# A change to a kernel

A Trainium2 kernel in raw Bass. Each change is traced through the code before it is run; then its result is given, and at the end why.

## The inputs

From the reference program:

~~~python
D_MODEL = 2048
BATCH = 1
SEQ = 256
DEPTH = 1
CTX_LEN = 256
GRID_W = 64
N_DIR = 2
MIX_WIDTH = D_MODEL
GLA_HEADS = 4
GLA_WIDTH = MIX_WIDTH // 2
GLA_DV = GLA_WIDTH // GLA_HEADS
GLA_DK = GLA_DV // 2
GLA_LR = 16
GLA_NORMALIZER = 16.0
MLSTM_HEADS = 4
MLSTM_WIDTH = MIX_WIDTH - GLA_WIDTH
MLSTM_DV = MLSTM_WIDTH // MLSTM_HEADS
MLSTM_DK = MLSTM_DV // 2
CHUNK = 64
D_FF = 128 * ((8 * D_MODEL // 3 + 127) // 128)
CONV_K = 3
EPS = 1e-6
PROJ_SIZES = (GLA_HEADS * GLA_DK, GLA_HEADS * GLA_DK, GLA_WIDTH, GLA_WIDTH, GLA_LR,
              MLSTM_HEADS * MLSTM_DK, MLSTM_HEADS * MLSTM_DK, MLSTM_WIDTH, MLSTM_WIDTH,
              N_DIR * 2 * MLSTM_HEADS)
PROJ_WIDTH = sum(PROJ_SIZES)
PROJ_SPLITS = tuple(int(s) for s in np.cumsum(PROJ_SIZES)[:-1])
DEPTH_2 = 2
PLE_DIM = 256
POOL_EXPAND = 2
E_POOL = POOL_EXPAND * D_MODEL
POOL_WINDOWS = (2, 4, 8, 16)
N_POOL_GROUPS = len(POOL_WINDOWS)
G_POOL = E_POOL // N_POOL_GROUPS
N_HEADS = D_MODEL // 128
V_DIM = 128
def setup_inputs(seed=0):
    out = dict(first_inputs(seed))
    for name, value in second_inputs(seed + 1).items():
        if name != "x":
            out[name + "_2"] = value
    return out
def setup_inputs(seed=0):
    import zlib
    import numpy as np
    out = dict(_drawn_inputs(seed))
    spreads = {}
    factors = {'mlstm_g_norm': 3.092,
     'conv_b': 8.0,
     'post_norm_2': 2.855,
     'pool_scale_2': 3.519,
     'mla_q_norm_2': 6.518,
     'mla_kv_norm_2': 4.033,
     'ple_norm_2': 23.098}
    for name, (base, spread) in spreads.items():
        noise = np.random.default_rng([zlib.crc32(name.encode()), seed]).standard_normal(out[name].shape)
        drawn = base * np.exp(spread * noise) if base else spread * noise
        out[name] = __import__('jax').numpy.asarray(drawn.astype(out[name].dtype))
    for name, factor in factors.items():
        out[name] = (out[name] * factor).astype(out[name].dtype)
    return out
~~~

## The kernel

This version passes the check below. Parts that the changes do not touch are left out, as marked.

~~~python
from contextlib import ExitStack
import numpy as np
import concourse.bass as bass
from concourse import mybir
F32 = mybir.dt.float32
F32R = mybir.dt.float32r
I32 = mybir.dt.int32
I8 = mybir.dt.int8
ALU = mybir.AluOpType
ACT = mybir.ActivationFunctionType
AX = mybir.AxisListType.X
P = 128
D = 2048
KD = D // P
T = 256
HEADS = 4
DK, DV = 128, 256
FF = 5504
KF = FF // P
EPS = 1e-6
# ... lines 21 to 23 left out
WINDOWS = (2, 4, 8, 16)
NH = 16
SM_SCALE = (128 + 64) ** -0.5
LEVELS = (128, 64, 32, 16, 8, 4, 2, 1)
BLOCKS = 16
SLOT = BLOCKS * P
RING, PAIR = 4, 2
ROUNDS = (8, 2, 7, 7)
MGROUPS = max(ROUNDS)
# ... lines 33 to 39 stand in the diff
BASE, COUNT, EVAC = {}, {}, {}
_s = _e = 0
for _n, _c, _v in PHASES:
    BASE[_n], COUNT[_n], EVAC[_n] = _s, _c, _e
    _s, _e = _s + _c, _e + _v
SLOTS = _s
MOD_AT = BASE["mix_out"] + 2
def loads_before(s):
    return EARLY if s < MOD_AT else MSLOTS
VEC, _w = {}, 0
# ... lines 50 to 74 stand in the diff
class Steps:
    def __init__(self, eng, sem, base=0):
        self.eng, self.sem, self.base, self.n = eng, sem, base, 0
    def start(self):
        self.eng.wait_ge(self.sem, self.base)
    def done(self, ins):
        ins.then_inc(self.sem, 1)
        self.n += 1
    def wait(self):
        if self.n:
            self.eng.wait_ge(self.sem, self.base + self.n)
def turns(eng, n, tail=0, lead=0):
    q = max((n - tail) // RING, 0)
    if q > lead + 1:
        for j in range(RING * lead):
            yield j // RING, j % RING
        with eng.Fori(lead, q) as i:
            for r in range(RING):
                yield i, r
    else:
        q = 0
    for j in range(RING * q, n):
        yield j // RING, j % RING
def build(nc, A, out):
    with ExitStack() as ctx:
        sems = {}
        def sem(name):
            if name not in sems:
                sems[name] = ctx.enter_context(nc.semaphore(name))
            return sems[name]
        arena0 = (nc.sbuf_base + 63) // 64 * 64
        ctx.enter_context(nc.sbuf_tensor("arena", [P, (nc.sbuf_usable_end - arena0 - 64) // 4], F32))
        def at(name, cols, kb, dt=F32, rows=P):
            return nc.alloc_sbuf_tensor_at(name, [rows, cols], dt, offset=arena0 + int(kb * KB))
        RAW = [at(f"raw{i}", SLOT, 8 * i) for i in range(RING)]
        HI = [at(f"hi{i}", SLOT, 32 + 8 * i, F32R) for i in range(PAIR)]
        LO = [at(f"lo{i}", SLOT, 48 + 8 * i, F32R) for i in range(PAIR)]
        vec = at("vec", NVEC, 64)
        mods = at("mods", 192, 67.5)
        eye = at("eye", P, 68.25)
        ones = at("ones", P, 68.75)
        ssq = at("ssq", T, 69.25)
        rs = at("rs", T, 70.25)
# ... lines 118 to 120 left out
        wk = lambda name, cols, kb, dt=F32, rows=P: at(name, cols, W0 + kb, dt, rows)
# ... lines 122 to 168 left out
        R = wk("R", KD * T, 134)
        tmpx = wk("tmpx", T, 118)
        tn = wk("tn", KD * T, 118)
        x2h, x2l = wk("x2h", KD * T, 86, F32R), wk("x2l", KD * T, 102, F32R)
        hh, hl = wk("hh", KF * T, 0, F32R), wk("hl", KF * T, 43, F32R)
# ... lines 174 to 178 left out
        UPW = 16 + T
        xph, xpl = wk("xph", KD * T, 96, F32R), wk("xpl", KD * T, 112, F32R)
# ... lines 181 to 183 left out
        up = [wk("up0", UPW, 128), wk("up1", UPW, 129.0625)]
        ws = [wk("ws0", UPW, 130.125), wk("ws1", UPW, 131.1875)]
        pf = wk("pf", T, 132.25)
        gt = [wk("gt0", 2 * T, 128), wk("gt1", 2 * T, 130)]
        O = wk("O", KD * T, 0)
        ot = wk("ot", KD * T, 16)
        pj0 = wk("pj0", KD * T, 32)
# ... lines 191 to 197 stand in the diff
        kpr = wk("kpr", 2 * T, 24)
        kp = wk("kp", 2 * T, 26)
        cs = wk("cs", 2 * T, 28)
        sg2 = wk("sg2", 16 * T, 32)
        lath, latl = wk("lath", 8 * T, 48, F32R), wk("latl", 8 * T, 56, F32R)
        ssqk = wk("ssqk", T, 30)
# ... lines 204 to 225 left out
        PS = [ctx.enter_context(nc.psum_tensor(f"ps{i}", [P, 512], F32)) for i in range(8)]
        raw_loaded = [sem(f"raw_loaded{i}") for i in range(RING)]
        hi_ready, lo_ready = sem("hi_ready"), sem("lo_ready")
        mod_used = sem("mod_used")
        slot_used = sem("slot_used")
        evacuated = sem("evacuated")
        def v(name, j=0, n=1):
            return vec[:, bass.ds(VEC[name] + j, n)] if not isinstance(j, int) else \
                vec[:, VEC[name] + j:VEC[name] + j + n]
        def blk(t, j, n=1):
            return t[:, bass.ds(j * T, n * T)] if not isinstance(j, int) else t[:, j * T:(j + n) * T]
# ... lines 237 to 245 left out
        def _(sp):
# ... lines 247 to 252 left out
            def after_split(q, s, r=None):
                sp.wait_ge(lo_ready, 2 * s + 2)
# ... lines 255 to 276 left out
            sp.dma_start(out, R[:, :]).then_inc(sem("stored"), 16)
            sp.wait_ge(sem("stored"), 16)
        @block.scalar
        def _(act):
            def split(phase, i, r, ahead=2):
                t = where(phase, i, r) + ahead
                if isinstance(t, int) and t >= SLOTS:
                    return
                p = BASE[phase] + r + ahead
                if isinstance(i, int):
                    p += RING * i
                    i = 0
                act.wait_ge(raw_loaded[p % RING], 16 * (i + p // RING + 1 + loads_before(p) // RING))
                if not isinstance(t, int) or t >= 2:
                    act.wait_ge(slot_used, t - 1)
                for h in range(2):
                    c = slice(h * SLOT // 2, (h + 1) * SLOT // 2)
                    act.activation(HI[p % PAIR][:, c], RAW[p % RING][:, c], ACT.Copy).then_inc(hi_ready, 1)
            def round_hi(name, dst, src, quads=4, order=lambda q: q):
                for n in range(quads):
# ... lines 297 to 305 stand in the diff
                    if hi:
                        for b in range(4 * q, 4 * q + 4):
                            ins = act.activation(blk(hi, b), blk(src, b), ACT.Copy, scale=v(gain, b))
                        ins.then_inc(sem("operand_hi"), 1)
                    act.activation(blk(dst, 4 * q, 4), blk(src, 4 * q, 4), ACT.Square).then_inc(sem("squares_ready"), 1)
            def mod_rows(n):
                act.wait_ge(mod_used, MSTART[n + 1])
                act.activation(mrows[n][:, :], PS[7][0:16, :], ACT.Copy).then_inc(sem("mod_rows"), 1)
# ... lines 314 to 316 left out
            for dst, name in ((lvl_words, "lvl"), (rep_sel, "rep_sel"), (sel_if, "sel_if"), (w_lr, "w_lr")):
                act.dma_start(dst[:, :], A[name]).then_inc(sem("tables_loaded"), 16)
# ... lines 319 to 321 left out
            for s in range(2):
                act.activation(sq[s][:, :], blk(xf, KD * s, KD), ACT.Square).then_inc(sem("squares_ready"), 1)
# ... lines 324 to 330 left out
            act.wait_ge(slot_used, BASE["lr"] + 1)
            act.activation(zlr[:, :], PS[0][:, :], ACT.Copy).then_inc(evacuated, 1)
            kview = K[:, :].rearrange("p (s b t) -> p s b t", s=2, b=8)
            for half, scale in ((0, 1.0), (1, DK ** -0.5)):
                for r in range(4):
                    b = 4 * half + r
                    split("key", half, r)
                    act.wait_ge(slot_used, BASE["key"] + b + 1)
                    act.activation(kview[:, :, b, :], PS[b % 2][:, :].rearrange("p (s t) -> p s t", s=2),
                                   ACT.Copy, scale=scale).then_inc(evacuated, 1)
            with act.Fori(0, 2) as i:
                for r in range(8):
                    split("value", 2 * i, r)
                    if r % 4 == 3:
                        act.wait_ge(slot_used, BASE["value"] + 8 * i + r + 1)
                        for tt in range(4):
                            act.activation(V[:, bass.ds(i * 1024 + (tt * 2048 + (r // 4) * 512), 512)],
                                           PS[4 * (r // 4) + tt][:, :], ACT.Copy).then_inc(evacuated, 1)
            for half, scale in ((0, DK ** -0.5), (1, 1.0)):
                for r in range(4):
                    b = 4 * half + r
                    split("query", half, r)
                    act.wait_ge(slot_used, BASE["query"] + b + 1)
                    act.activation(blk(Q, b), PS[b % 2][:, 0:T], ACT.Copy, scale=scale).then_inc(evacuated, 1)
# ... lines 355 to 387 left out
            for g in range(2):
                act.wait_ge(sem("gla_sum"), g + 1)
                act.activation(rgrp[:, g * 512:(g + 1) * 512], PS[4 + g][:, :], ACT.Sqrt, bias=v("eps"),
                               scale=1.0 / DV).then_inc(sem("gla_root"), 1)
# ... lines 392 to 409 left out
            act.dma_start(R[:, :], A["xt"][:, 0:KD * T]).then_inc(sem("R_loaded"), 16)
            for n in range(9):
                h, d = n // 2, n % 2
                if n < 8:
# ... lines 414 to 416 left out
                    for t in range(2, 4):
                        c = t * 64 + 32 * d + h
                        act.activation(W[:, t * T:(t + 1) * T], blk(neg_g, 4 * d + h), ACT.Exp,
                                       bias=gtok[:, c:c + 1]).then_inc(sem("w_ctx"), 1)
                    act.wait_ge(sem("w_arg"), n + 1)
                    act.activation(W[:, 0:2 * T], W[:, 0:2 * T], ACT.Exp).then_inc(sem("w_x"), 1)
                if n >= 2 and d == 0:
                    act.wait_ge(sem("ml_h"), h)
                    act.activation(tmpo[:, :], blk(omix, 2 * h - 2, 2), ACT.Square).then_inc(sem("ml_sq"), 1)
                    act.wait_ge(sem("ml_sum"), h)
                    act.activation(rden[(h - 1) % 2][:, :], PS[7][:, 0:T], ACT.Sqrt, bias=v("eps"),
                                   scale=1.0 / DV).then_inc(sem("ml_root"), 1)
# ... lines 429 to 434 left out
            def ff_silu(j, b):
                act.wait_ge(sem("conv"), 9 * j + 9)
                act.activation(sil[b][:, :], acc[b][:, :], ACT.Silu, bias=v("conv_b", j)).then_inc(sem("ff_silu"), 1)
            def ff_hi(j, b):
                act.wait_ge(sem("ff_made"), j + 1)
                act.activation(blk(hh, j), ht[b][:, :], ACT.Copy).then_inc(sem("ff_hi"), 1)
            for i, r in turns(act, 2 * KF, lead=1):
                split("up", i, r)
                j, b = 2 * i + r // 2, r // 2
                first = isinstance(i, int) and i == 0 and r < 2
                if r % 2 == 0:
# ... lines 446 to 449 left out
                    act.wait_ge(slot_used, where("up", i, r) + 1)
                    if not isinstance(i, int) or i:
                        act.wait_ge(sem("ff_silu"), j - 1)
                    act.activation(pad[b][:, :].rearrange("p (y x) -> p y x", x=66)[:, 1:1 + GRID_H, 1:1 + GRID_W],
                                   PS[r][:, 0:T].rearrange("p (y x) -> p y x", x=GRID_W), ACT.Copy).then_inc(sem("pad_ready"), 1)
                    act.activation(acc[b][:, :], PS[r][:, 0:T], ACT.Copy, scale=v("conv_w", 9 * j + 4)).then_inc(sem("gate_used"), 1)
                elif not first:
# ... lines 457 to 468 stand in the diff
                    u = 2 * i + r // 2
                    if r % 2:
                        act.wait_ge(sem("pool_made"), u + 1)
                        act.activation(blk(ph, u), pf[:, :], ACT.Copy).then_inc(sem("pool_hi"), 1)
                        act.wait_ge(evacuated, EVAC["pool_in"] + (4 * i + (r + 1)))
                        act.activation(blk(sg, u), blk(sg, u), ACT.Silu).then_inc(sem("sg_ready"), 1)
            for i, r in turns(act, 16):
                split("group", i, r)
                s = 4 * i + r
                act.wait_ge(evacuated, EVAC["group"] + s + 1)
                act.activation(blk(y2h, 2 * s, 2), gt[r % 2][:, :], ACT.Copy).then_inc(sem("y2_hi"), 1)
            def p_operand(tag, ptr, pth):
                act.dma_start(ptr[:, :], A["pt"][:, tag * 2 * T:(tag + 1) * 2 * T]).then_inc(sem(f"p{tag}_loaded"), 16)
                act.wait_ge(sem(f"p{tag}_loaded"), 16)
                act.activation(pth[:, :], ptr[:, :], ACT.Copy).then_inc(sem(f"p{tag}_hi"), 1)
            def proj(tag, pj, s):
                split(f"proj{tag}", 0, s)
                act.wait_ge(slot_used, BASE[f"proj{tag}"] + s + 1)
                for b in range(4):
                    ins = act.activation(blk(pj, 8 * s + 2 * b, 2), PS[4 + b][:, :], ACT.Copy)
                ins.then_inc(evacuated, 1)
# ... lines 490 to 495 left out
            def gate(tag, tail=0):
                name = f"plegate{tag}"
                for i, r in turns(act, 16, tail, lead=1):
                    u = 4 * i + r
                    split(name, i, r)
                    act.wait_ge(evacuated, EVAC[name] + u + 1)
                    act.activation(sgt[r % 2][:, :], sgt[r % 2][:, :], ACT.Sigmoid).then_inc(sem(f"gate{tag}_ready"), 1)
# ... lines 503 to 506 left out
            def gated_hi(u):
                act.wait_ge(sem("gate0_used"), u + 2)
                act.activation(blk(xmh, u), blk(R, u), ACT.Copy, scale=v("pre1", u)).then_inc(sem("operand_hi"), 1)
            act.wait_ge(slot_used, BASE["pool_out"])
# ... lines 511 to 513 left out
            for b in range(8):
                act.wait_ge(sem("O_copied"), b + 1)
                c = 2 * ((b + 4) % 8)
                act.activation(blk(ot, c, 2), blk(O, c, 2), ACT.Square).then_inc(sem("squares_ready"), 1)
# ... lines 518 to 523 left out
            act.activation(cs[:, 0:T], ang[1][:, :], ACT.Sin, bias=v("halfpi"), scale=-1.0).then_inc(sem("rope_cs"), 1)
# ... lines 525 to 534 left out
            for s in range(6):
# ... lines 536 to 539 left out
                for b in range(2):
                    dst = blk(qn, 4 * s + 2 * b, 2) if s < 4 else blk(qraw, 2 * b, 2)
# ... lines 542 to 556 left out
            for n in range(NH + 3):
                if n < NH:
# ... lines 559 to 561 left out
                    for t, c in ((0, slice(0, P)), (1, slice(P, 3 * P))):
                        act.activation(p_[n % 3][:, c], s_[n % 2][:, c], ACT.Exp, bias=stat[:, 8 * n + t:8 * n + t + 1],
                                       scale=SM_SCALE, accum_out=stat[:, 8 * n + 2 + t:8 * n + 3 + t]).then_inc(sem("p_exp"), 1)
# ... lines 565 to 582 left out
        def _(dve):
            own = Steps(dve, sem("vector_steps"))
            def split(phase, i, r, ahead=2):
                t = where(phase, i, r) + ahead
                if isinstance(t, int) and t >= SLOTS:
                    return
                p = BASE[phase] + r + ahead
                for h in range(2):
                    c = slice(h * SLOT // 2, (h + 1) * SLOT // 2)
                    dve.wait_ge(hi_ready, 2 * t + h + 1)
                    dve.tensor_tensor(LO[p % PAIR][:, c], RAW[p % RING][:, c], HI[p % PAIR][:, c].bitcast(F32),
                                      ALU.subtract).then_inc(lo_ready, 1)
            def recip(name, dst):
                dve.wait_ge(sem("norm_root"), reached("root", name, 1))
                own.done(dve.reciprocal(dst, dst))
                own.wait()
            def rest(name, q, hi, lo, src, at=None):
                dve.wait_ge(sem("operand_hi"), reached("hi", name, q + 1))
                q = q if at is None else at
                dve.tensor_tensor(blk(lo, 4 * q, 4), blk(src, 4 * q, 4), blk(hi, 4 * q, 4).bitcast(F32),
                                  ALU.subtract).then_inc(sem("operand_rest"), 1)
# ... lines 604 to 623 left out
            def gained_rest(name, q, src, gain, hi, lo):
                dve.wait_ge(sem("operand_hi"), reached("hi", name, q + 1))
                for b in range(4 * q, 4 * q + 4):
                    ins = dve.scalar_tensor_tensor(blk(lo, b), blk(src, b), v(gain, b), blk(hi, b).bitcast(F32),
                                                   ALU.mult, ALU.subtract)
                ins.then_inc(sem("operand_rest"), 1)
            def add_squares(name, src, count=4):
                dve.wait_ge(sem("squares_ready"), reached("squares", name, count))
                dve.tensor_reduce(ssq[:, :], src[:, 0:KD * T].rearrange("p (k t) -> p t k", t=T), AX,
                                  ALU.add).then_inc(sem("ssq_ready"), 1)
# ... lines 634 to 646 left out
                                  ALU.add).then_inc(sem("ssq_ready"), 1)
# ... lines 648 to 691 left out
            for n in range(8):
                step = 1 if n < 4 else -1
                for s, dst in ((0, cumx), (1, cumc)):
                    src = loga[:, n * 512 + s * T:n * 512 + (s + 1) * T][:, ::step]
# ... lines 696 to 763 left out
            own.done(dve.tensor_scalar(ri[:, :], PS[5][0:64, :], v("gate_b", 0)[0:64, :], None, ALU.add))
            own.done(dve.tensor_scalar(rf[:, :], PS[6][0:64, :], v("gate_b", 1)[0:64, :], None, ALU.add))
# ... lines 766 to 791 left out
            for n in range(9):
# ... lines 793 to 808 left out
                if n >= 1:
# ... lines 810 to 821 left out
                    n2 = PS[4 + d][:, :].rearrange("p (a t) -> p a t", t=T)
# ... lines 823 to 845 left out
            for i, r in turns(dve, 16):
# ... lines 847 to 849 left out
                dve.scalar_tensor_tensor(blk(R, u), PS[r % 2][:, 0:T], mods[:, bass.ds(64 + 2 * u, 1)], blk(R, u),
                                         ALU.mult, ALU.add).then_inc(evacuated, 1)
                dve.wait_ge(evacuated, EVAC["mix_out"] + u + 1)
                accumulate(Steps(dve, sem("square_steps"), reached("steps", "n2") + 2 * u), blk(R, u), tmpx)
# ... lines 854 to 858 left out
            def ff_product(j, b):
                dve.wait_ge(sem("ff_silu"), j + 1)
                dve.wait_ge(slot_used, BASE["up"] + 2 * j + 2)
                if not isinstance(j, int) or j >= 2:
                    dve.wait_ge(sem("ff_x"), j - 1)
                dve.tensor_tensor(ht[b][:, :], sil[b][:, :], PS[2 * b + 1][:, 0:T], ALU.mult).then_inc(sem("ff_made"), 1)
            def ff_rest(j, b):
                dve.wait_ge(sem("ff_hi"), j + 1)
                dve.tensor_tensor(blk(hl, j), ht[b][:, :], blk(hh, j).bitcast(F32), ALU.subtract).then_inc(sem("ff_x"), 1)
            TAPS = ((accb, 0), (acc, 1), (accb, 2), (acc, 3), (accb, 6), (acc, 5), (accb, 8), (acc, 7))
            def conv(j, b, steps):
                pv = pad[b][:, :].rearrange("p (y x) -> p y x", x=66)
                for n in steps:
                    if n >= 2:
                        dve.wait_ge(sem("conv"), 9 * j + (n if n == 8 else n - 1))
                    if n == 8:
                        dve.tensor_tensor(acc[b][:, :], acc[b][:, :], accb[b][:, :], ALU.add).then_inc(sem("conv"), 1)
                        continue
                    total, t = TAPS[n]
# ... lines 878 to 880 left out
                    ins = dve.tensor_scalar(a3, window, tap, None, ALU.mult) if n == 0 else \
                        dve.scalar_tensor_tensor(a3, window, tap, a3, ALU.mult, ALU.add)
                    ins.then_inc(sem("conv"), 1)
            for i, r in turns(dve, 2 * KF, lead=1):
                split("up", i, r)
                j, b = 2 * i + r // 2, r // 2
                first = isinstance(i, int) and i == 0 and r < 2
                if r % 2 == 0:
                    if not first:
                        ff_product(j - 1, 1 - b)
                    dve.wait_ge(sem("gate_used"), j + 1)
                    if not isinstance(j, int) or j >= 2:
                        dve.wait_ge(sem("conv"), 9 * j - 9)
                    conv(j, b, range(5))
                else:
                    conv(j, b, range(5, 9))
                    if not first:
# ... lines 898 to 927 stand in the diff
                        if r % 2:
                            dve.wait_ge(slot_used, where("pool_in", i, r) + 1)
                            dve.tensor_tensor(blk(sg, u), PS[r][:, 0:T], rs[:, :], ALU.mult).then_inc(evacuated, 1)
                            dve.wait_ge(sem("pool_hi"), u + 1)
                            dve.tensor_tensor(blk(pl, u), pf[:, :], blk(ph, u).bitcast(F32), ALU.subtract).then_inc(sem("pool_x"), 1)
                            continue
                        buf = up[r // 2]
                        st = Steps(dve, sem("window_steps"), 8 * sum(range(2, g + 2)) + (g + 2) * (u - 8 * g))
                        dve.wait_ge(slot_used, where("pool_in", i, r) + 1)
                        dve.wait_ge(sem("pool_x"), u)
                        dve.tensor_tensor(buf[:, 16:UPW], PS[r][:, 0:T], rs[:, :], ALU.mult).then_inc(evacuated, 1)
                        dve.wait_ge(evacuated, EVAC["pool_in"] + (4 * i + (r + 1)))
                        src = buf
                        for l in range(g + 1):
                            dst, lag = ws[l % 2], 1 << l
                            st.done(dve.tensor_tensor(dst[:, 16:UPW], src[:, 16:UPW], src[:, 16 - lag:UPW - lag], ALU.add))
                            st.wait()
                            src = dst
                        st.done(dve.tensor_tensor(src[:, 16:32], src[:, 16:32], v("corr", 16 * g, 16), ALU.mult))
                        st.wait()
                        dve.scalar_tensor_tensor(pf[:, :], src[:, 16:UPW], 1.0 / WINDOWS[g], buf[:, 16:UPW],
                                                 ALU.mult, ALU.subtract).then_inc(sem("pool_made"), 1)
            dve.wait_ge(sem("sg_ready"), 32)
            for i, r in turns(dve, 16):
                split("group", i, r)
                s = 4 * i + r
                dve.wait_ge(slot_used, where("group", i, r) + 1)
# ... lines 955 to 959 left out
                ins.then_inc(evacuated, 1)
                dve.wait_ge(sem("y2_hi"), s + 1)
                dve.tensor_tensor(blk(y2l, 2 * s, 2), gt[r % 2][:, :], blk(y2h, 2 * s, 2).bitcast(F32),
                                  ALU.subtract).then_inc(sem("y2_x"), 1)
            def p_rest(tag, ptr, pth, ptl):
                dve.wait_ge(sem(f"p{tag}_hi"), 1)
                dve.tensor_tensor(ptl[:, :], ptr[:, :], pth[:, :].bitcast(F32), ALU.subtract).then_inc(sem(f"p{tag}_x"), 1)
            def after_block(tag, squares, xh_, xl_):
                split(f"proj{tag}", 0, 0)
                recip(f"post{tag}", rs[:, :])
                for q in range(5):
                    if q < 4:
                        for b in range(4 * q, 4 * q + 4):
                            own.done(dve.scalar_tensor_tensor(blk(O, b), blk(O, b), v(f"post{tag}", b), rs[:, :], ALU.mult, ALU.mult))
                        own.wait()
                        dve.tensor_tensor(blk(R, 4 * q, 4), blk(R, 4 * q, 4), blk(O, 4 * q, 4), ALU.add).then_inc(sem("part_ready"), 1)
# ... lines 976 to 992 left out
                    dve.wait_ge(sem("operand_hi"), reached("hi", "m", 1) + u)
                    dve.scalar_tensor_tensor(blk(xml, u), blk(R, u), v("pre1", u), blk(xmh, u).bitcast(F32),
                                             ALU.mult, ALU.subtract).then_inc(sem("operand_rest"), 1)
# ... lines 996 to 1021 left out
            own.done(dve.tensor_scalar(ang[0][:, :], ang[2][:, :], v("invf"), None, ALU.mult))
# ... lines 1023 to 1047 left out
            for j in range(26):
                split("mla_in", j // 4, j % 4)
                dst = blk(ql, j) if j < 8 else blk(kpr, j - 8) if j < 10 else blk(sg2, j - 10)
# ... lines 1051 to 1065 left out
            dve.wait_ge(sem("operand_rest"), reached("x", "lat", 2))
# ... lines 1067 to 1078 left out
            for n in range(NH + 4):
# ... lines 1080 to 1091 left out
                if 1 <= n <= NH:
# ... lines 1093 to 1096 left out
                    own.wait()
# ... lines 1098 to 1106 left out
                if n >= 4:
                    h = n - 4
                    dve.wait_ge(sem("y3_hi"), h + 1)
                    dve.tensor_tensor(blk(y3l, h), yt[h % 2][:, :], blk(y3h, h).bitcast(F32), ALU.subtract).then_inc(sem("y3_x"), 1)
            clear_ssq()
            p_rest(1, ptr1, pth1, ptl1)
            for i, r in turns(dve, 16):
                split("mla_out", i, r)
                u = 4 * i + r
                dve.wait_ge(evacuated, EVAC["mla_out"] + u + 1)
                accumulate(Steps(dve, sem("square_steps"), reached("steps", "post1") + 2 * u), blk(O, u), tmpq)
# ... lines 1118 to 1120 left out
        def _(pe):
            def mm3(o, wh, wl, ah, al, start, stop, swap=False):
                kw = dict(skip_group_check=True)
                if swap:
                    pe.matmul(o, ah, wh, start=start, stop=False, **kw)
                    pe.matmul(o, ah, wl, start=False, stop=False, **kw)
                    return pe.matmul(o, al, wh, start=False, stop=stop, **kw)
                pe.matmul(o, wh, ah, start=start, stop=False, **kw)
                pe.matmul(o, wh, al, start=False, stop=False, **kw)
                return pe.matmul(o, wl, ah, start=False, stop=stop, **kw)
            def slot(phase, i, r, product, count=BLOCKS):
                s = where(phase, i, r)
                p = (BASE[phase] + r) % PAIR
                for n in range(count):
                    if n % (count // 2) == 0:
                        pe.wait_ge(lo_ready, 2 * s + n // (count // 2) + 1)
                    c = slice(n * SLOT // count, (n + 1) * SLOT // count)
                    ins = product(n, HI[p][:, c], LO[p][:, c])
                ins.then_inc(slot_used, 1)
# ... lines 1140 to 1146 stand in the diff
                    return mm3(PS[bank][:, 0:T], h, l, blk(ah, n), blk(al, n), n == 0, n == 15)
                slot(phase, i, r, product)
            def out_major(phase, i, r, ah, al, operand=None):
                u = 4 * i + r
                if not isinstance(u, int) or EVAC[phase] + u - 1 > 0:
                    pe.wait_ge(evacuated, EVAC[phase] + u - 1)
                out_block(phase, i, r, ah, al, r % 2, operand)
            def sum_squares(name, kind, o=None, src=None):
                done = dict(SHARED[kind])[name]
                pe.wait_ge(sem({"steps": "square_steps", "ssq": "ssq_ready"}[kind]), reached(kind, name, done))
                src = ssq[:, :] if src is None else src
                o = PS[2][:, 0:T] if o is None else o
                pe.matmul(o, ones[:, :], src, start=True, stop=True, skip_group_check=True).then_inc(sem("norm_sum"), 1)
            def add_squares(name, src, o, quads=4):
                per = dict(SHARED["squares"])[name] // quads
                for q in range(quads):
                    pe.wait_ge(sem("squares_ready"), reached("squares", name, per * (q + 1)))
                    for b in range(KD // quads * q, KD // quads * (q + 1)):
                        ins = pe.matmul(o, ones[:, :], blk(src, b), start=b == 0, stop=b == KD - 1, skip_group_check=True)
                ins.then_inc(sem("norm_sum"), 1)
            def mod_block(u, n, place, g, start=False, stop=False):
                k = 4 * (u % 4) + n
                lo = k * MW + 2 * (MGROUPS - 1 - g)
                ins = pe.matmul(PS[7][0:16, :], cwin[:, lo:lo + 16], RAW[place][:, n * 512:(n + 1) * 512], start=start, stop=stop,
                                skip_group_check=True)
# ... lines 1172 to 1179 left out
            def fill(count):
                for _ in range(count):
# ... lines 1182 to 1185 left out
                    if n == 0:
                        pe.wait_ge(raw_loaded[q % RING], 16 * (q // RING + 1))
# ... lines 1188 to 1191 left out
            pe.wait_ge(sem("ssq_ready"), reached("ssq", "n1", 2))
            pe.wait_ge(sem("ones_ready"), 1)
            pe.matmul(PS[2][:, :], ones[:, :], ssqx[:, :], start=True, stop=True).then_inc(sem("norm_sum"), 1)
# ... lines 1195 to 1204 left out
                        pe.wait_ge(sem("operand_rest"), reached("x", "x1", n // 2 + 2))
# ... lines 1206 to 1244 left out
            for d in range(2):
# ... lines 1246 to 1255 left out
                for g in range(2):
                    if d:
                        pe.wait_ge(sem("state_ready"), 2)
                    for h in (2 * g, 2 * g + 1):
                        for t in range(2):
                            ins = pe.matmul(PS[2 + g][:, (h % 2) * DV:(h % 2 + 1) * DV], kend_t[:, t * 512 + h * P:t * 512 + (h + 1) * P],
                                            V[:, (2 + t) * 2048 + h * DV:(2 + t) * 2048 + (h + 1) * DV], start=t == 0, stop=t == 1,
                                            skip_group_check=True)
# ... lines 1264 to 1266 left out
            for n in range(2 * NL):
# ... lines 1268 to 1277 left out
                for a in range(4 if l == 0 else 8):
# ... lines 1279 to 1284 left out
                    ins = pe.matmul(o, qk[n % 2][:, ck:ck + P], qk[n % 2][:, cq:cq + P], start=True, stop=True,
                                    skip_group_check=True)
# ... lines 1287 to 1350 left out
            for n in range(9):
                h, d = n // 2, n % 2
                if n < 8:
# ... lines 1354 to 1359 left out
                    for a in range(3):
                        if a == 2 and n:
                            pe.wait_ge(sem("ml_taken"), n)
                        for t in range(4):
# ... lines 1364 to 1366 left out
                            ins = pe.matmul(o, w, W[:, t * T:(t + 1) * T], start=t == 0, stop=t == 3, skip_group_check=True)
                    ins.then_inc(sem("ml_done"), 1)
                if n >= 2 and d == 0:
# ... lines 1370 to 1374 left out
                    for a in range(2):
                        ins = pe.matmul(PS[7][:, 0:T], ones[:, :], tmpo[:, a * T:(a + 1) * T], start=a == 0, stop=a == 1)
                    ins.then_inc(sem("ml_sum"), 1)
            for i, r in turns(pe, 16, lead=1):
                out_major("mix_out", i, r, yh, yl, "y")
            sum_squares("n2", "steps")
            for i, r in turns(pe, 2 * KF, lead=1):
# ... lines 1382 to 1391 stand in the diff
                        PS[n // 2][:, (n % 2) * T:(n % 2 + 1) * T], h, l, blk(ah, u), blk(al, u), first and n % 2 == 0, False))
                for r in range(4):
                    one(0, r, r, first=r == 0)
                n = COUNT[phase] // 4
                with pe.Fori(1, n) as i:
                    for r in range(4):
# ... lines 1398 to 1411 stand in the diff
                pe.wait_ge(evacuated, EVAC["group"] + u - 1)
                slot("group", i, r, lambda n, h, l: mm3(
                    PS[r % 2][:, (n // 8) * T:(n // 8 + 1) * T], h, l, blk(ph, 8 * i + n % 8), blk(pl, 8 * i + n % 8),
                    n % 8 == 0, n % 8 == 7))
            pe.wait_ge(sem("y2_x"), 16)
            k_major("pool_out", y2h, y2l)
            def proj(tag, pth, ptl, s):
                if s:
                    pe.wait_ge(evacuated, EVAC[f"proj{tag}"] + 1)
                slot(f"proj{tag}", 0, s, lambda n, h, l: mm3(
                    PS[4 + n // 4][:, (n // 2 % 2) * T:(n // 2 % 2 + 1) * T], h, l, blk(pth, n % 2), blk(ptl, n % 2),
                    n % 2 == 0, n % 2 == 1))
            def gate(tag, gh, gl, tail=0):
                for i, r in turns(pe, 16, tail, lead=1):
# ... lines 1426 to 1442 left out
            pe.wait_ge(sem("operand_rest"), reached("x", "lat", 2))
            pe.wait_ge(evacuated, EVAC["uq"])
            for name, n_slots, first in (("uq", 6, 0), ("uk", 4, 4)):
                for s in range(n_slots):
                    e = EVAC[name] + (s - 1)
                    pe.wait_ge(evacuated, e)
# ... lines 1449 to 1451 left out
            for s in range(4):
                pe.wait_ge(evacuated, EVAC["uv"] + s - 1)
# ... lines 1454 to 1459 left out
            pe.wait_ge(evacuated, EVAC["mla_out"])
            pe.wait_ge(sem("q_rot"), 2)
            for n in range(NH + 3):
                if n < NH:
# ... lines 1464 to 1466 left out
                    for t in range(2):
# ... lines 1468 to 1470 left out
                        for a in range(2):
                            ins = pe.matmul(o, qp[row:row + 32, (4 * a + m) * T + t * P:(4 * a + m) * T + (t + 1) * P],
                                            kp[row:row + 32, a * T:a * T + (t + 1) * P], start=False, stop=a == 1,
                                            skip_group_check=True)
# ... lines 1475 to 1483 left out
                if n >= 3:
# ... lines 1485 to 1492 left out
                    pe.matmul(o[:, P:T], vb, w[:, 2 * P:3 * P], start=False, stop=True,
                              skip_group_check=True).then_inc(sem("pv_done"), 1)
            pe.wait_ge(sem("y3_x"), 16)
            for i, r in turns(pe, 16):
# ... lines 1497 to 1499 left out
            sum_squares("post1", "steps")
            proj(1, pth1, ptl1, 1)
            gate(1, fxh, fxl, tail=4)
def blocks(w, outs=None):
    k, n = w.shape
    return w.reshape(k // P, P, n // P, P).transpose(2, 1, 0, 3)
def slots(w):
    b = blocks(w)
# ... lines 1508 to 1513 stand in the diff
    k, n = w.shape
    return w.reshape(k // 512, 4, P, n // 512, 512).transpose(3, 0, 2, 1, 4).reshape(-1, P, SLOT)
def rows(a):
    return a.reshape(-1, P).T
def tokens(a):
    t, f = a.shape
    return a.reshape(t, f // P, P).transpose(2, 1, 0).reshape(P, -1)
def lay_out(x):
    A = {}
    w_in = x["w_in"][0]
    gq, gk, gv, gg, glr, mq, mk, mv, mo, mg = np.split(w_in, np.cumsum(
        [512, 512, 1024, 1024, 16, 512, 512, 1024, 1024]), axis=1)
    up_w = x["w_up"][0]
    gate_up = blocks(up_w).reshape(2, KF, P, SLOT).transpose(1, 0, 2, 3).reshape(2 * KF, P, SLOT)
    mi = x["mla_w_in_2"][0]
    k1, k2 = mi[:, 1024:1056], mi[:, 1056:1088]
    uq = x["mla_w_uq_2"][0].reshape(512, NH, 192)
    pe1 = uq[:, :, 128:160].reshape(512, 4, 1, P)
    pe2 = uq[:, :, 160:192].reshape(512, 4, 1, P)
    ukv = x["mla_w_ukv_2"][0].reshape(512, NH, 256)
    grp = x["pool_w_group_2"][0]
# ... lines 1535 to 1541 stand in the diff
              slots(np.concatenate([mi[:, :1024]] + [k1] * 4 + [k2] * 4 + [mi[:, 1088:]], 1)),
              slots(uq[:, :, :128].reshape(512, 2048)),
              slots(np.concatenate([pe1, pe2], 2).reshape(512, 1024)),
              slots(ukv[:, :, :128].reshape(512, 2048)), wide_slots(ukv[:, :, 128:].reshape(512, 2048)),
              slots(x["mla_w_out_2"][0]), slots(x["ple_w_proj_2"][1]), slots(x["ple_w_gate_2"][1])]
    w = np.concatenate(parts)
    A["weights"] = np.concatenate([mod[:EARLY], w[:MOD_AT], mod[EARLY:], w[MOD_AT:]])
    assert w.shape[0] == SLOTS and mod.shape[0] == MSLOTS
    c2 = np.stack([rows(x["c"][0]), rows(x["c_ctx"])], 2).reshape(P, 2 * KD)
    gate_b = np.zeros((P, 2), np.float32)
    for d in range(2):
        gate_b[32 * d:32 * d + HEADS] = x["mlstm_b_gate"][0, d].T
    one = np.ones((P, 1), np.float32)
    invf = (np.float32(10000.0) ** (-np.arange(0, 64, 2, dtype=np.float32) / np.float32(64))).astype(np.float32)
    corr = np.concatenate([w / np.minimum(np.arange(16) + 1, w) for w in WINDOWS]).astype(np.float32)
    cols = {"c2": c2, "b_mod": rows(x["b_mod"][0]), "g1": rows(x["g_norm1"][0]), "g2": rows(x["g_norm2"][0]),
            "gfin": rows(x["g_final"]), "conv_w": x["conv_w"][0].reshape(9, KF, P).transpose(2, 1, 0).reshape(P, -1),
            "conv_b": rows(x["conv_b"][0]), "lr_b": rows(x["gla_b_lr"][0].reshape(-1)), "gla_g": rows(x["gla_g_norm"][0]),
            "ml_g": rows(x["mlstm_g_norm"][0]), "pre0": rows(x["pre_norm_2"][0]), "pre1": rows(x["pre_norm_2"][1]),
# ... lines 1561 to 1567 stand in the diff
    A["pt"] = np.concatenate([tokens(x["p_2"][0, 0]), tokens(x["p_2"][1, 0])], 1)
    A["pos"] = np.broadcast_to(x["positions_2"].astype(np.int32, copy=False), (P, T))
    A["w_lr"] = x["gla_w_lr"][0].transpose(1, 0, 2).reshape(16, 8 * P)
    i, j = np.arange(P)[:, None], np.arange(P)[None, :]
    lv = []
    for d in range(2):
        for h in LEVELS[1:]:
# ... lines 1575 to 1577 left out
    rep = np.zeros((64, 8, P), np.float32)
    for n in range(8):
        rep[32 * (n // 4) + n % 4, n] = 1.0
    A["rep_sel"] = rep.reshape(64, -1)
    sel = np.zeros((32, 2, 64), np.float32)
# ... lines 1583 to 1606 left out
~~~

## The check

Each version is built for the chip and then run in the instruction-level simulator with its race detector on. The run must end, and the outputs must be finite and agree with the reference within bounds. A version can fail by a data race, a semaphore race, a deadlock, NaN or inf, wrong values, a read of memory that it has not written, or a refusal by the build. The simulator fills memory that was never written with NaN and refuses most reads of bytes that still belong to an earlier tile.

## Change 1, to the kernel above

~~~diff
--- before.py
+++ after.py
@@ -33,7 +33,7 @@
 MSTART = [4 * sum(ROUNDS[:n]) for n in range(len(ROUNDS) + 1)]
 EARLY, MSLOTS = MSTART[2], MSTART[-1]
 PHASES = [("lr", 1, 1), ("key", 8, 8), ("value", 16, 16), ("query", 8, 8),
-          ("gate", 16, 16), ("mix_out", 16, 16), ("up", 2 * KF, 0), ("down", KF, 0),
+          ("gate", 16, 16), ("mix_out", 16, 16), ("up", 2 * KF, 0), ("down", KF, 16),
           ("pool_in", 64, 64), ("group", 16, 16), ("pool_out", 32, 0), ("proj0", 2, 2),
           ("plegate0", 16, 16), ("mla_in", 26, 26), ("uq", 6, 6), ("uk", 4, 4), ("uv", 4, 4),
           ("mla_out", 16, 16), ("proj1", 2, 2), ("plegate1", 16, 16)]
@@ -50,25 +50,27 @@
 for _n, _c in [("c2", 2 * KD), ("b_mod", 96), ("g1", 16), ("g2", 16), ("gfin", 16), ("conv_w", 9 * KF),
                ("conv_b", KF), ("lr_b", 8), ("gla_g", 2), ("ml_g", 2), ("pre0", 16), ("pre1", 16),
                ("post0", 16), ("post1", 16), ("pscale", 32), ("ple0", 16), ("ple1", 16),
-               ("q_norm", 4), ("kv_norm", 4), ("gate_b", 2), ("eps", 1), ("invf", 1), ("halfpi", 1),
+               ("q_norm", 4), ("kv_norm", 4), ("gate_b", 2), ("eps", 1), ("invf", 1), ("halfpi", 1), ("eps2", 1),
                ("corr", 64)]:
     VEC[_n] = _w
     _w += _c
 NVEC = _w
 KB = 1024
+def down_ended(s):
+    return [o for o in range(KD) if (KF * (o + 1) - 1) // BLOCKS == s]
 FILL = (16, 4, 4, 4, 12, 12, 48)
 TWO_PI = (6.28125, 0.00193500518798828125, float(2 * np.pi - 6.28125 - 0.00193500518798828125))
 SHARED = {
     "sum": [(n, 1) for n in ("n1", "n2", "nf", "np", "post0", "ple0", "m", "q", "kv", "post1", "ple1")],
-    "root": [(n, 1) for n in ("n1", "n2", "nf", "np", "post0", "ple0", "m", "q", "kv", "post1", "ple1")],
+    "root": [(n, 1) for n in ("n1", "n2", "np", "nf", "post0", "ple0", "m", "q", "kv", "post1", "ple1")],
     "ssq": [("n1", 2)] + [(n, 1) for n in ("np", "ple0", "ple1")],
-    "part": [(n, 4) for n in ("nf", "np", "ple0", "ple1")],
-    "squares": [("n1", 2), ("nf", 4), ("np", 4), ("post0", 8), ("ple0", 4), ("ple1", 4)],
+    "part": [(n, 4) for n in ("ple0", "ple1")],
+    "squares": [("n1", 2), ("post0", 8), ("ple0", 4), ("ple1", 4)],
     "steps": [("n2", 32), ("m", 32), ("q", 8), ("kv", 8), ("post1", 32)],
 }
 SHARED["made"] = [("x1", 8), ("y", 4), ("n2", 4), ("lat", 2)]
 for _k in ("hi", "x"):
-    SHARED[_k] = [("x1", 8), ("y", 4), ("n2", 4), ("np", 4), ("ple0", 4), ("m", 16), ("lat", 2), ("ple1", 4)]
+    SHARED[_k] = [("x1", 8), ("y", 4), ("n2", 4), ("np", 16), ("ple0", 4), ("m", 16), ("lat", 2), ("ple1", 4)]
 def reached(kind, name, n=0):
     names = [a for a, _ in SHARED[kind]]
     return sum(c for _, c in SHARED[kind][:names.index(name)]) + n
@@ -191,7 +193,9 @@
         pth0, ptl0, ptr0 = wk("pth0", 2 * T, 48, F32R), wk("ptl0", 2 * T, 50, F32R), wk("ptr0", 2 * T, 52)
         gxh, gxl = wk("gxh", KD * T, 64, F32R), wk("gxl", KD * T, 80, F32R)
         sgt = [wk("sgt0", T, 54), wk("sgt1", T, 55)]
-        sqp = wk("sqp", KD * T, 64)
+        nsq = [wk("nsq0", T, 86), wk("nsq1", T, 87)]
+        psq = [wk("psq0", T, 88), wk("psq1", T, 89)]
+        ssqn, rs1, gp = wk("ssqn", T, 90), at("rs1", T, 69.25), wk("gp", KD, 92)
         rsq = wk("rsq", T, 14.5)
         xmh, xml = wk("xmh", KD * T, 96, F32R), wk("xml", KD * T, 112, F32R)
         ql = wk("ql", 8 * T, 16)
@@ -297,9 +301,9 @@
                     act.wait_ge(sem("operand_made"), reached("made", name, n + 1))
                     q = order(n)
                     act.activation(blk(dst, 4 * q, 4), blk(src, 4 * q, 4), ACT.Copy).then_inc(sem("operand_hi"), 1)
-            def root(name, dst, src, n):
+            def root(name, dst, src, n, eps="eps"):
                 act.wait_ge(sem("norm_sum"), reached("sum", name, 1))
-                act.activation(dst, src, ACT.Sqrt, bias=v("eps"), scale=1.0 / n).then_inc(sem("norm_root"), 1)
+                act.activation(dst, src, ACT.Sqrt, bias=v(eps), scale=1.0 / n).then_inc(sem("norm_root"), 1)
             def square(name, dst, src, gain=None, hi=None):
                 for q in range(4):
                     act.wait_ge(sem("part_ready"), reached("part", name, q + 1))
@@ -457,12 +461,17 @@
                     ff_hi(j - 1, 1 - b)
             ff_silu(KF - 1, 0)
             ff_hi(KF - 1, 0)
-            for i, r in turns(act, KF):
-                split("down", i, r)
-            square("nf", tn, R)
-            root("nf", rs[:, :], PS[0][:, 0:T], D)
-            square("np", sqp, R, "pre0", xph)
-            root("np", rs[:, :], PS[4][:, 0:T], D)
+            for s in range(KF):
+                split("down", s // RING, s % RING)
+                for o in down_ended(s):
+                    act.wait_ge(evacuated, EVAC["down"] + o + 1)
+                    act.activation(blk(xph, o), blk(R, o), ACT.Copy, scale=gp[:, o:o + 1]).then_inc(sem("operand_hi"), 1)
+                    if o >= 2:
+                        act.wait_ge(sem("down_sum"), 2 * (o - 1))
+                    act.activation(nsq[o % 2][:, :], blk(R, o), ACT.Square).then_inc(sem("down_sq"), 1)
+                    act.activation(psq[o % 2][:, :], blk(R, o), ACT.Square, scale=v("gfin", o)).then_inc(sem("down_sq"), 1)
+            root("np", rs[:, :], PS[6][:, T:2 * T], D, "eps2")
+            root("nf", rs1[:, :], PS[6][:, 0:T], D)
             with act.Fori(0, 16) as i:
                 for r in range(4):
                     split("pool_in", i, r)
@@ -898,30 +907,42 @@
                         ff_rest(j - 1, 1 - b)
             ff_product(KF - 1, 0)
             ff_rest(KF - 1, 0)
-            for i, r in turns(dve, KF):
-                split("down", i, r)
-            dve.wait_ge(slot_used, BASE["down"] + KF)
-            for b in range(KD):
-                ins = dve.scalar_tensor_tensor(blk(R, b), PS[b // 2][:, (b % 2) * T:(b % 2 + 1) * T],
-                                               mods[:, 160 + 2 * b:161 + 2 * b], blk(R, b), ALU.mult, ALU.add)
-                if b % 4 == 3:
-                    ins.then_inc(sem("part_ready"), 1)
-            recip("nf", rs[:, :])
-            for q in range(5):
-                if q < 4:
-                    for b in range(4 * q, 4 * q + 4):
-                        ins = dve.scalar_tensor_tensor(blk(R, b), blk(R, b), v("gfin", b), rs[:, :], ALU.mult, ALU.mult)
-                    ins.then_inc(sem("part_ready"), 1)
-                if q:
-                    gained_rest("np", q - 1, R, "pre0", xph, xpl)
-            add_squares("np", sqp)
             for t in (up[0], up[1], ws[0]):
                 own.done(dve.memset(t[:, :], 0.0))
             dve.memset(ws[1][:, :], 0.0).then_inc(sem("ups_zeroed"), 1)
+            own.done(dve.tensor_tensor(gp[:, :], v("gfin", 0, KD), v("pre0", 0, KD), ALU.mult))
+            own.wait()
+            def down_rest(o):
+                dve.wait_ge(sem("operand_hi"), reached("hi", "np", o + 1))
+                dve.scalar_tensor_tensor(blk(xpl, o), blk(R, o), gp[:, o:o + 1], blk(xph, o).bitcast(F32),
+                                         ALU.mult, ALU.subtract).then_inc(sem("operand_rest"), 1)
+                dve.wait_ge(sem("down_sq"), 2 * o + 2)
+                if o:
+                    dve.wait_ge(sem("down_sum"), 2 * o)
+                for total, t in ((ssq, nsq), (ssqn, psq)):
+                    ins = dve.tensor_tensor(total[:, :], total[:, :], t[o % 2][:, :], ALU.add) if o else \
+                        dve.tensor_copy(total[:, :], t[0][:, :])
+                    ins.then_inc(sem("down_sum"), 1)
+            for s in range(KF):
+                split("down", s // RING, s % RING)
+                for o in down_ended(s):
+                    if o < KD - 1:
+                        dve.wait_ge(sem("down_out"), o + 1)
+                    else:
+                        dve.wait_ge(slot_used, BASE["down"] + KF)
+                    dve.scalar_tensor_tensor(blk(R, o), PS[4 + o % 2][:, 0:T], mods[:, 160 + 2 * o:161 + 2 * o], blk(R, o),
+                                             ALU.mult, ALU.add).then_inc(evacuated, 1)
+                    if o:
+                        down_rest(o - 1)
+            down_rest(KD - 1)
+            dve.wait_ge(sem("down_sum"), 2 * KD)
+            dve.scalar_tensor_tensor(ssqn[:, :], ssq[:, :], EPS, ssqn[:, :], ALU.mult, ALU.add).then_inc(sem("ssq_ready"), 1)
             dve.wait_ge(sem("ups_zeroed"), 1)
             recip("np", rs[:, :])
+            recip("nf", rs1[:, :])
             for g in range(4):
                 with dve.Fori(4 * g, 4 * g + 4) as i:
+                    dve.scalar_tensor_tensor(blk(R, i), blk(R, i), v("gfin", i), rs1[:, :], ALU.mult, ALU.mult)
                     for r in range(4):
                         split("pool_in", i, r)
                         u = 2 * i + r // 2
@@ -1140,7 +1161,7 @@
             def out_block(phase, i, r, ah, al, bank, operand=None):
                 def product(n, h, l):
                     if operand and isinstance(i, int) and i + r == 0:
-                        if operand == "m":
+                        if operand in ("m", "np"):
                             pe.wait_ge(sem("operand_rest"), reached("x", operand, n + 1))
                         elif n % 4 == 0:
                             pe.wait_ge(sem("operand_rest"), reached("x", operand, n // 4 + 1))
@@ -1382,10 +1403,20 @@
                 if not isinstance(i, int) or i:
                     pe.wait_ge(sem("ff_made" if r % 2 else "gate_used"), 2 * i + (r // 2 - 1))
                 out_block("up", i, r, x2h, x2l, r, "n2")
-            pe.wait_ge(sem("gate_used"), KF)
-            pe.wait_ge(sem("ff_made"), KF)
-            pe.wait_ge(sem("ff_x"), KF)
-            pe.wait_ge(sem("norm_root"), reached("root", "n2", 1))
+            for c in range(KF * KD):
+                s, b, o, k = BASE["down"] + c // BLOCKS, c % BLOCKS, c // KF, c % KF
+                if k == 0 and o >= 2:
+                    pe.wait_ge(evacuated, EVAC["down"] + o - 1)
+                if o == 0 and k in (0, KF - 2, KF - 1):
+                    pe.wait_ge(sem("ff_x"), max(k, KF - 3) + 1)
+                if b % 8 == 0:
+                    pe.wait_ge(lo_ready, 2 * s + b // 8 + 1)
+                w = slice(b * P, (b + 1) * P)
+                ins = mm3(PS[4 + o % 2][:, 0:T], HI[s % PAIR][:, w], LO[s % PAIR][:, w], blk(hh, k), blk(hl, k), k == 0, k == KF - 1)
+                if b == BLOCKS - 1:
+                    ins.then_inc(slot_used, 1)
+                elif k == KF - 1:
+                    ins.then_inc(sem("down_out"), 1)
             def k_major(phase, ah, al):
                 def one(i, r, u, first=False):
                     return slot(phase, i, r, lambda n, h, l: mm3(
@@ -1398,14 +1429,14 @@
                         one(i, r, 4 * i + r)
                 for u in range(4 * n, COUNT[phase]):
                     one(n, u % 4, u)
-            k_major("down", hh, hl)
-            add_squares("nf", tn, PS[0][:, 0:T])
             for i, r in turns(pe, 64, lead=1):
                 if not isinstance(i, int) or i:
                     pe.wait_ge(evacuated, EVAC["pool_in"] + (4 * i + (r - 3)))
                 out_block("pool_in", i, r, xph, xpl, r, "np")
                 if isinstance(i, int) and i + r == 0:
-                    sum_squares("np", "ssq", PS[4][:, 0:T])
+                    pe.wait_ge(sem("ssq_ready"), reached("ssq", "np", 1))
+                    pe.matmul(PS[6][:, 0:T], ones[:, :], ssq[:, :], start=True, stop=True, skip_group_check=True).then_inc(sem("norm_sum"), 1)
+                    pe.matmul(PS[6][:, T:2 * T], ones[:, :], ssqn[:, :], start=True, stop=True, skip_group_check=True).then_inc(sem("norm_sum"), 1)
             for i, r in turns(pe, 16):
                 u = 4 * i + r
                 pe.wait_ge(sem("pool_x"), 8 * i + 8)
@@ -1508,6 +1539,8 @@
     n, _, kb, _ = b.shape
     per = BLOCKS // kb
     return b.reshape(n // per, per, P, kb, P).transpose(0, 2, 1, 3, 4).reshape(n // per, P, SLOT)
+def stream_slots(w):
+    return blocks(w).transpose(0, 2, 1, 3).reshape(-1, BLOCKS, P, P).transpose(0, 2, 1, 3).reshape(-1, P, SLOT)
 def k_slots(w):
     return w.reshape(-1, P, SLOT)
 def wide_slots(w):
@@ -1535,7 +1568,7 @@
     mod = wide_slots(x["w_mod"][0])
     parts = [slots(np.concatenate([glr, mg, np.zeros((D, P - 32), np.float32)], 1)),
              slots(gk), slots(mk), wide_slots(np.concatenate([gv, mv], 1)), slots(gq), slots(mq), slots(gg), slots(mo),
-             slots(x["w_out"][0]), gate_up, k_slots(x["w_down"][0]),
+             slots(x["w_out"][0]), gate_up, stream_slots(x["w_down"][0]),
              slots(x["pool_w_in_2"][0]).reshape(2, 32, P, SLOT).transpose(1, 0, 2, 3).reshape(64, P, SLOT)]
     parts += [slots(g) for g in grp]
     parts += [k_slots(x["pool_w_out_2"][0]), slots(x["ple_w_proj_2"][0]), slots(x["ple_w_gate_2"][0]),
@@ -1561,7 +1594,7 @@
             "post0": rows(x["post_norm_2"][0]), "post1": rows(x["post_norm_2"][1]), "pscale": rows(x["pool_scale_2"][0]),
             "ple0": rows(x["ple_norm_2"][0]), "ple1": rows(x["ple_norm_2"][1]), "q_norm": rows(x["mla_q_norm_2"][0]),
             "kv_norm": rows(x["mla_kv_norm_2"][0]), "gate_b": gate_b, "eps": one * np.float32(EPS),
-            "invf": np.tile(invf, 4)[:, None], "halfpi": one * np.float32(np.pi / 2), "corr": one * corr[None]}
+            "invf": np.tile(invf, 4)[:, None], "halfpi": one * np.float32(np.pi / 2), "eps2": one * np.float32(EPS * EPS), "corr": one * corr[None]}
     A["vec"] = np.concatenate([cols[n] for n in VEC], 1).astype(np.float32, copy=False)
     A["eye"] = np.eye(P, dtype=np.float32)
     A["xt"] = np.concatenate([tokens(x["x"][0]), tokens(x["ctx"][0])], 1)
~~~

### Trace

1. Inventory, in the order of the diff.
- PHASES: "down" gets 16 evacuations.
- VEC gains "eps2". `down_ended` is new. "root" swaps nf and np, "part" and "squares" lose nf and np, and "hi"/"x" give np 16.
- Buffers: `sqp` goes. nsq, psq, ssqn and gp arrive at wk 86..92, and `rs1` at 69.25.
- ACT `root` takes an eps name. The ACT down loop makes xph and squares, then two roots from PS[6].
- DVE: memsets move earlier, `gp`, `down_rest`, per-block evacuation, a combined sum, two reciprocals, and R scaling inside pool_in.
- PE: per-k wait for "np", a streamed down over PS[4]/PS[5], and sums in PS[6].
- Host: `stream_slots` and the eps2 column.

2. Vector table size. The widths sum to 32+96+48+387+43+8+2+2+32+32+32+32+4+4+2+1+1+1+1+64 = 824 floats, or 3296 bytes. The room from 64 to 67.5 KB is 3584 bytes. `A["vec"]` is concatenated in VEC order, so eps2 lands under its own name.

3. Does the weight layout match the PE walk? `blocks` gives (out, Pk, kblk, Pn). The transpose gives (out, kblk, Pk, Pn), flattened as o*43+k, and 688/16 = 43 slots, each [P, 16*128]. PE uses `o, k = c // KF, c % KF` and `b = c % BLOCKS`, the same order.

4. PE increments. A block ends at c = 43(o+1)-1. Block 0 ends at c=42 (slot 2, b=10) and increments down_out to 1. Block 7 ends at c=343 (slot 21, b=7) and gives 8. `b == 15` together with `k == 42` needs 43(o+1) divisible by 16, which is only o=15. There slot_used is incremented, and DVE waits `slot_used, BASE["down"] + KF` for exactly that block. Every slot gets one slot_used, and down_out reaches 15, so the counts agree.

5. Waits for hh/hl. At o=0, k=0 the wait is ff_x 41, covering blocks 0..40. At k=41 it is 42, and at k=42 it is 43. Each block k needs k+1, so the values are sufficient. Slots 0 and 1 of down were split during up. Slot 2 is split after `ff_rest(KF-1, 0)`, which depends on no down slot, so no cycle arises.

6. Removed PE waits: gate_used KF, ff_made KF and norm_root n2. Banks 0..3 are next written by pool_in. PE has by then passed ff_x 43, which follows ff_hi 43, ff_made 43, ff_silu 43 and the convolution, and that follows gate_used 43. The n2 root read PS[2], and the printed PE code next touches that bank in up, whose code is unchanged. Down itself writes only banks 4 and 5.

7. Bank reuse in down. For o=2 PE waits `EVAC["down"] + 1`, the evacuation of block 0 from PS[4]. For o=15 it waits +14, block 13 from PS[5]. DVE reads one bank while PE writes the other, so no collision on a bank × quadrant. One accumulation group per bank is open at a time.

8. Can the loops wait on each other? At s=2 ACT splits slot 4 once slot 2 is used, then waits evacuation 1. DVE splits slot 4, sees down_out 1 and evacuates. PE needs evacuation 1 only at c=86, in slot 5, whose split comes later: ACT's split at s=3 follows its block 0 work, which needs DVE's evacuation alone. At o=1 (s=5) DVE evacuates and then runs `down_rest(0)`, needing operand_hi 1 and down_sq 2, both given by ACT at s=2. ACT at o=2 waits down_sum 2, given by `down_rest(0)`. At o=15 ACT waits 28, given by `down_rest(13)`. DVE's last `down_rest(15)` needs operand_hi 16 and down_sq 32, given after evacuation 16. Progress holds.

9. nsq/psq overwrites. Block o writes index o%2 after down_sum 2(o-1), meaning blocks 0..o-2 are added. The running totals on DVE wait `down_sum, 2 * o` before reading back. That satisfies the skill's VectorE warning that DRAIN does not make a same-engine read-after-write safe.

10. Memory aliases. hl ends at 43+43 = 86, where nsq starts. nsq, psq, ssqn, gp and xph lie over x2h (86..102) and x2l. PE reads of x2 end with up. `ff_product(KF-1, 0)` waits slot_used at BASE up + 86 before gp is written, and ACT's first write follows evacuation 1. gp occupies 64 bytes at 92, below xph at 96. xpl runs 112..128 and up starts at 128.

11. The moved memsets write 128..132.2, possibly over the gate scratch whose offsets are in left-out lines. `ff_rest(KF-1, 0)` has already waited ff_hi 43, so ACT's reads of ht and acc and DVE's work before the last product are complete. Only that last DVE read of ht[0] is unfenced before the first memset. Whether they overlap is not printed. No fault follows from printed lines.

12. rs1 shares bytes with ssq. The combine reads ssq and increments ssq_ready to 3. PE reads ssq (norm_sum 3) and then ssqn (norm_sum 4). ACT's first root waits 4, since np is fourth in "sum", so both matmuls are done before `root("nf", rs1...)` writes. norm_root becomes 3 for np and 4 for nf, and the two recips wait 3 and 4. Both sums in PS[6] are single matmuls, so clearing bits loses no data.

13. Arithmetic. Let S1 be the sum of R² and S2 the sum of (gfin·R)². The product of both norms is 1/sqrt(S2/D + eps(S1/D + eps)), which is 1/sqrt((S2 + eps·S1)/D + eps²). The code forms `ssq*EPS + ssqn`, takes PS[6][:, T:2T], scale 1/D and bias eps2. xph is R times gfin·pre0, and pool_in multiplies by rs. The values match.

14. Scaling of R. `Fori(4g, 4g+4)` over g visits 0..15 once each, with gfin i and rs1 after recip and its wait. ACT's reads of R are complete by down_sq 32. Later DVE uses of R follow many waited DVE instructions.

15. PE "np" waits per n up to 16, and DVE increments operand_rest 16 times. part_ready and squares lose exactly the removed increments. gp is written with own.done and own.wait before DVE's first evacuation increment, which ACT waits on. The stt operands are one PSUM tensor, SBUF [P,1] scalars or an immediate, which are legal.

16. Weighing. No printed line gives a fault. The riskiest access is rs1 over ssq, closed by the first root's wait for norm_sum 4; next is gp over x2h, closed by the slot_used wait in `ff_product`. The residual doubt is the unseen scratch offsets under the early memsets, and any left-out use of a removed name. The forecast is a pass.

Verdict before the run: it passes the check (chance of passing: 86 in 100).

### Result

The version passed the check.

## Why change 1 passed

A near version failed with a data race:

~~~text
RaceCondition: Single-core race (core 0)
READ(rs1_170) without proper synchronization with prior op WRITE(sg_145) which is DVE instruction #1652, but this READ is only synchronized with DVE instructions through #1649.
Prior Instruction I-4921 : DVE TensorTensor out=[dt.float32@sg_145_set:R[DVE_tmp_4926][[8192, 128], [1, 256]]] in=[dt.float32@ps3_set:[[512, 128], [1, 256]], dt.float32@rs_62_set:[[256, 128], [1, 256]]] op=AluOpType.mult  update:S[evacuated]++1
[cut]
~~~

From that version to this one:

~~~diff
--- before.py
+++ after.py
@@ -196,5 +196,5 @@
         nsq = [wk("nsq0", T, 86), wk("nsq1", T, 87)]
         psq = [wk("psq0", T, 88), wk("psq1", T, 89)]
-        ssqn, rs1, gp = wk("ssqn", T, 90), wk("rs1", T, 91), wk("gp", KD, 92)
+        ssqn, rs1, gp = wk("ssqn", T, 90), at("rs1", T, 69.25), wk("gp", KD, 92)
         rsq = wk("rsq", T, 14.5)
         xmh, xml = wk("xmh", KD * T, 96, F32R), wk("xml", KD * T, 112, F32R)
~~~

The change lengthens the life of the "nf" reciprocal. The DVE statement `blk(R, i) ... v("gfin", i), rs1[:, :]` now reads `rs1` in all 16 trips of the pool_in loops, and those same loops write `blk(sg, u)`. So `rs1` must lie outside `sg`. The line that does this is `at("rs1", T, 69.25)`. These are the bytes of `ssq`, below `rs` at 70.25. Their last reader is ordered too: `root("nf", rs1[:, :], ...)` comes after the "np" root, which waits for norm_sum 4, and both sum matmuls have finished by then.

The near version had `wk("rs1", T, 91)`. Its message names a READ of `rs1_170` against a prior WRITE to `sg_145` by a DVE multiply from `ps3` and `rs`. That is `dve.tensor_tensor(blk(sg, u), PS[r][:, 0:T], rs[:, :], ALU.mult)` at r = 3. The next trip's read was synchronized only through #1649, and the write is #1652.

The message gives `sg` a row of 8192 floats, or 32 KiB. Its offset is not printed. If it spans 64 to 96, as is likely, u = 27 lands on 91 and would destroy `rs1` before trips 14 and 15; those values are not run. The rule, from the message: bytes read in each trip on DVE may not alias a DVE write that no wait or explicit drain orders.

On a chip. No chip run of this version is shown, and a pass in the simulator leaves that open.

The trace in hindsight. The forecast was right, and steps 12 and 14 carry most of it. Step 12 orders the `ssq` reads before `rs1` is written, with norm_sum 4 and norm_root 3 and 4, and these recount correctly. Step 14 covers the 16 trips. Neither compares `rs1` with what pool_in writes, and step 10 lists aliases without `sg`, so the risk that broke the near version was left unexamined. Step 11 rested on left-out scratch offsets. The pass settles the doubts of steps 11 and 16 for the checker only.

To carry over. When a change makes a scratch value live on into a later loop, compare its bytes with every buffer that loop writes, including writes by the same engine at register offsets, as well as with the earlier owner of those bytes.
